# A change to a kernel

A Trainium2 kernel in raw Bass. Each change is traced through the code before it is run; then its result is given, and at the end why.

## The inputs

From the reference program:

~~~python
D_MODEL = 1024
BATCH = 1
SEQ = 512
DEPTH = 1
D_MIX = D_MODEL
HEAD_SIZE = 64
RWKV_DIM = D_MIX // 2
RWKV_HEADS = RWKV_DIM // HEAD_SIZE
POOL_DIM = D_MIX - RWKV_DIM
POOL_WINDOWS = (2, 4, 8, 16)
POOL_GROUPS = len(POOL_WINDOWS)
POOL_GROUP_DIM = POOL_DIM // POOL_GROUPS
DECAY_LORA = max(32, int(round(1.8 * D_MODEL ** 0.5 / 32)) * 32)
AAA_LORA = max(32, int(round(1.8 * D_MODEL ** 0.5 / 32)) * 32)
GATE_LORA = max(32, int(round(0.6 * D_MODEL ** 0.8 / 32)) * 32)
N_DIR = 2
RWKV_IN = 3 * RWKV_DIM + N_DIR * DECAY_LORA + N_DIR * AAA_LORA + GATE_LORA
D_IN = RWKV_IN + POOL_DIM
RWKV_SPLITS = (RWKV_DIM, 2 * RWKV_DIM, 3 * RWKV_DIM,
               3 * RWKV_DIM + N_DIR * DECAY_LORA,
               3 * RWKV_DIM + N_DIR * DECAY_LORA + N_DIR * AAA_LORA)
GN_EPS = 64e-5
RMS_EPS = 1e-5
N_KEYS = 128
N_EXPERTS = N_KEYS * N_KEYS
PEER_HEADS = 8
PEER_TOPK = 16
PEER_QDIM = 256
PEER_KHALF = PEER_QDIM // 2
PEER_BLOCK = 128
CHUNK = 64
N_PREV_CHUNKS = 8
def setup_inputs(seed=0):
    out = dict(first_inputs(seed))
    for name, value in second_inputs(seed + 1).items():
        if name != "x":
            out[name + "_2"] = value
    return out
def setup_inputs(seed=0):
    import zlib
    import numpy as np
    out = dict(_drawn_inputs(seed))
    spreads = {}
    factors = {'k_k': 3.299,
     'ln_x_w': 3.224,
     'ln_x_b': 3.119,
     'n1_g_2': 5.155,
     'n2_g_2': 5.327,
     'rel_bias_2': 4.732,
     'n3_g_2': 7.283,
     'nf_g_2': 2.781}
    for name, (base, spread) in spreads.items():
        noise = np.random.default_rng([zlib.crc32(name.encode()), seed]).standard_normal(out[name].shape)
        drawn = base * np.exp(spread * noise) if base else spread * noise
        out[name] = __import__('jax').numpy.asarray(drawn.astype(out[name].dtype))
    for name, factor in factors.items():
        out[name] = (out[name] * factor).astype(out[name].dtype)
    return out
~~~

## The kernel

This version passes the check below. Parts that the changes do not touch are left out, as marked.

~~~python
import numpy as np
from contextlib import ExitStack
import concourse.bass as bass
from concourse import mybir
F32 = mybir.dt.float32
F32R = mybir.dt.float32r
U32 = mybir.dt.uint32
ALU = mybir.AluOpType
ACT = mybir.ActivationFunctionType
AX = mybir.AxisListType
P = 128
T = 512
TT = T // P
D = 1024
KD = D // P
HEAD = 64
PAIRS = 4
# ... lines 18 to 22 left out
RMS_EPS1 = 1e-5
RMS_EPS2 = 1e-6
N_KEYS = 128
TOPK = 16
PH = 8
SLOTS = PH * TOPK
D_FF = 2816
KF = D_FF // P
# ... lines 31 to 33 left out
DS = bass.ds
B_R, B_K, B_V, B_WD, B_AD, B_GD, B_POOL, N_IN1 = 0, 4, 8, 12, 13, 14, 16, 20
N_SHIFT = 16
GATE_REST = 32
C_QA, C_KA, C_VA, C_QB, C_KB, C_VB, C_QI, C_KI, C_WI, C_GA, C_GB, N_IN2 = 0, 4, 8, 12, 16, 17, 18, 22, 23, 24, 32, 40
# ... lines 39 to 56 left out
class Signals:
    def __init__(self, nc, ctx):
        self.nc, self.used = nc, []
        ctx.callback(self.close)
# ... lines 61 to 66 left out
class Own:
    def __init__(self, eng, sem, base=0):
        self.eng, self.sem, self.base, self.n = eng, sem, base, 0
    def add(self, ins):
        ins.then_inc(self.sem, 1)
        self.n += 1
    def wait(self, back=0):
        self.eng.wait_ge(self.sem, self.base + (self.n - back))
# ... lines 75 to 77 left out
def hold(eng, sem, value, pace):
    eng.wait_ge(sem, value)
    eng.sem_inc(pace, 1)
def bcast(ap, axis, n):
# ... lines 82 to 105 stand in the diff
        w_hi = ctx.enter_context(nc.sbuf_tensor(f"{tag}_w_hi", [P, SLOT, kt, P], F32R))
        w_lo = ctx.enter_context(nc.sbuf_tensor(f"{tag}_w_lo", [P, SLOT, kt, P], F32R))
        out = ctx.enter_context(nc.psum_tensor(f"{tag}_out", [P, RING, T], F32))
        w_in = [signal(f"{tag}_weights{b}") for b in range(SLOT)]
        rounded = signal(f"{tag}_rounded")
        parted = signal(f"{tag}_parted")
        ev = evacuation
# ... lines 113 to 135 stand in the diff
                    sp.dma_start(raw[:, b % SLOT], source(i * RING + (b + SLOT))).then_inc(w_in[b % SLOT], 16)
# ... lines 137 to 186 stand in the diff
    def scalar(self, nc, act, i, b):
        pass
    def vector(self, nc, dve, i, b):
        xb = at_block(self.x, i * RING + b)
# ... lines 191 to 213 stand in the diff
    def scalar(self, nc, act, i, b):
        if b % 2 == 0:
            n = i * (RING // 2) + b // 2
            for first in (C_GA, C_GB):
                g = at_block(self.pr, n + first)
                ins = nc.scalar.activation(g, g, ACT.Sigmoid)
            ins.then_inc(self.half, 1)
    def vector(self, nc, dve, i, b):
        if b % 2:
            n = i * (RING // 2) + b // 2
            dve.wait_ge(self.half, n + 1)
            ga, gb = at_block(self.pr, n + C_GA), at_block(self.pr, n + C_GB)
            nc.vector.tensor_tensor(ga, self.out[:, b - 1], ga, ALU.mult)
# ... lines 227 to 243 stand in the diff
                nc.scalar.activation(sq[:, k], x[:, k], ACT.Square).then_inc(squared, 1)
# ... lines 245 to 254 stand in the diff
                if k % 2:
                    pe.wait_ge(own, 1 + (k + 1) // 2)
                else:
# ... lines 258 to 269 stand in the diff
            for k in range(1, KD, 2):
                nc.vector.tensor_tensor(sq[:, k], x[:, k], x[:, k], ALU.mult).then_inc(own, 1)
            dve.wait_ge(rooted, 1)
# ... lines 273 to 284 stand in the diff
        rest = ctx.enter_context(nc.sbuf_tensor("shift_rest", [P, N_SHIFT], F32))
        q = ctx.enter_context(nc.sbuf_tensor("shift_sum", [P, 4, T], F32))
        factors, kept, added, put, own, pace = (
            signal(f"shift_{n}") for n in ("factors", "kept", "added", "put", "own", "pace"))
        rounds = N_SHIFT // 4
        block = ctx.enter_context(nc.Block())
# ... lines 291 to 293 left out
        def _(dve):
# ... lines 295 to 298 left out
            nc.vector.tensor_scalar(rest[:, :], rest[:, :], -1.0, 1.0, ALU.mult, ALU.add).then_inc(factors, 1)
            with dve.Fori(0, rounds) as i:
                for b in range(4):
                    n = 4 * i + b
                    dve.wait_ge(kept, n + 1)
                    nc.vector.scalar_tensor_tensor(out=q[:, b], in0=cols(n, 0), scalar=mu0[:, DS(n, 1)], in1=q[:, b],
                                                   op0=ALU.mult, op1=ALU.add).then_inc(own, 1)
                for b in range(4):
                    n = 4 * i + b
                    dve.wait_ge(own, n + 4)
                    nc.vector.scalar_tensor_tensor(out=q[:, b], in0=cols(n, 2), scalar=mu1[:, DS(n, 1)], in1=q[:, b],
                                                   op0=ALU.mult, op1=ALU.add).then_inc(added, 1)
# ... lines 311 to 322 left out
def rwkv_operands(nc, q, lora, vec, consts, ar, bk, kk, kd_sum, w_end):
    with ExitStack() as ctx:
        signal = Signals(nc, ctx)
        omk = ctx.enter_context(nc.sbuf_tensor("omk", [P, PAIRS], F32))
        nrm = ctx.enter_context(nc.sbuf_tensor("nrm", [P, T], F32))
        sq = ctx.enter_context(nc.sbuf_tensor("kk_sq", [P, PAIRS, T], F32))
# ... lines 329 to 348 left out
        own = signal("operands_own")
        reset = consts("reset")
        block = ctx.enter_context(nc.Block())
# ... lines 352 to 443 left out
        signal = Signals(nc, ctx)
        def sb(name, *shape):
            return ctx.enter_context(nc.sbuf_tensor(name, [P, 2, PAIRS, *shape], F32))
# ... lines 447 to 460 left out
        own = signal("rec_own")
# ... lines 462 to 471 left out
        for e, name, last in (("a", "WideU", "N2T"), ("v", "WideA", "Y")):
# ... lines 473 to 479 left out
            def _(dve):
                for w in (Vw, Bw, Kw, Aw, Uw, MTw):
                    nc.vector.memset(w[:, :, :, :], 0.0)
            @block.gpsimd
            def _(pool):
                for w in (a_w, b_w, k_w, v_w, Sw, S):
                    nc.gpsimd.memset(w[:, :, :, :], 0.0)
        block = ctx.enter_context(nc.Block())
# ... lines 488 to 711 left out
        signal = Signals(nc, ctx)
# ... lines 713 to 724 left out
        scaled = signal("pool_scaled")
        stored = signal("pool_stored")
        own = signal("pool_own")
        block = ctx.enter_context(nc.Block())
        @block.sync
        def _(sp):
            sp.dma_start(w_sb[:, :, :], pool_w.rearrange("p (g n) -> p g n", g=4)).then_inc(got, 16)
            sp.dma_start(ic[:, :, :], inv_counts.rearrange("p (g n) -> p g n", g=4)).then_inc(got, 16)
            sp.wait_ge(scaled, 4)
            sp.dma_start(y_dram, mixed[:, :, :].rearrange("p g t -> p (g t)")).then_inc(stored, 16)
            sp.wait_ge(stored, 16)
        @block.scalar
        def _(act):
            act.wait_ge(own, 1)
            nc.scalar.copy(wide[:, :, pad:pad + T], p[:, B_POOL:B_POOL + 4, 1:T + 1]).then_inc(padded, 1)
            for g in range(4):
                act.wait_ge(mixed_s, g + 1)
                nc.scalar.activation(mixed[:, g], out[:, g], ACT.Copy, scale=scale[:, g:g + 1]).then_inc(scaled, 1)
# ... lines 743 to 759 left out
        def _(pe):
            pe.wait_ge(got, 32)
            for g in range(4):
                pe.wait_ge(pooled_s, g + 1)
                nc.tensor.matmul(out[:, g], w_sb[:, g], pooled[:, g], start=True, stop=True).then_inc(mixed_s, 1)
def gate_and_bonus(nc, q, kd_sum, g_up, r_k, consts, v, gate_dram, bonus_dram):
    with ExitStack() as ctx:
        signal = Signals(nc, ctx)
# ... lines 768 to 779 left out
        own = signal("gb_own")
        block = ctx.enter_context(nc.Block())
        @block.sync
        def _(sp):
            sp.dma_start(up[:, :, :], g_up.rearrange("p (a n) -> p a n", a=2)).then_inc(got, 16)
            sp.wait_ge(made, PAIRS)
            sp.dma_start(gate_dram, gate[:, :, :].rearrange("p a t -> p (a t)")).then_inc(stored, 16)
            sp.wait_ge(bonuses, PAIRS)
            sp.dma_start(bonus_dram, rk[:, :, :].rearrange("p a t -> p (a t)")).then_inc(stored, 16)
            sp.wait_ge(stored, 32)
        @block.scalar
        def _(act):
            nc.scalar.activation(q[:, B_GD:B_GD + 2], q[:, B_GD:B_GD + 2], ACT.Sigmoid).then_inc(sig, 1)
            nc.scalar.copy(v[:, :, :], q[:, B_V:B_V + PAIRS])
            for p in range(PAIRS):
                act.wait_ge(gates, p + 1)
                nc.scalar.copy(gate[:, p], out[:, 0, p]).then_inc(made, 1)
# ... lines 797 to 809 left out
        def _(dve):
            for p in range(PAIRS):
                nc.vector.scalar_tensor_tensor(out=rk[:, p], in0=q[:, B_R + p], scalar=r_k[:, p:p + 1], in1=kd_sum[:, p],
                                               op0=ALU.mult, op1=ALU.mult).then_inc(rks, 1)
            for p in range(PAIRS):
                dve.wait_ge(sums, p + 1)
                nc.vector.tensor_tensor(rk[:, p], out[:, 1, p], q[:, B_V + p], ALU.mult).then_inc(bonuses, 1)
def head_norm(nc, o, lnw, lnb, consts, saved, y):
    with ExitStack() as ctx:
        signal = Signals(nc, ctx)
        c = ctx.enter_context(nc.sbuf_tensor("centred", [P, PAIRS, T], F32))
        sq = ctx.enter_context(nc.sbuf_tensor("centred_sq", [P, PAIRS, T], F32))
        gate = ctx.enter_context(nc.sbuf_tensor("gate_again", [P, PAIRS, T], F32))
        bonus = ctx.enter_context(nc.sbuf_tensor("bonus_again", [P, PAIRS, T], F32))
        epst = ctx.enter_context(nc.sbuf_tensor("gn_eps", [P, 1], F32))
        out = ctx.enter_context(nc.psum_tensor("gn_out", [P, 2, PAIRS, T], F32))
        got = signal("saved_in")
        added = signal("directions_added")
# ... lines 828 to 831 left out
        own = signal("gn_own")
        block = ctx.enter_context(nc.Block())
        @block.sync
        def _(sp):
            for dst, src in ((gate[:, :, :], saved[0]), (bonus[:, :, :], saved[1]), (y[:, PAIRS:2 * PAIRS], saved[2])):
                sp.dma_start(dst, src.rearrange("p (a t) -> p a t", a=PAIRS)).then_inc(got, 16)
            sp.wait_ge(got, 48)
        @block.tensor
        def _(pe):
            for p in range(PAIRS):
                pe.wait_ge(added, p + 1)
                nc.tensor.matmul(out[:, 0, p], consts("heads"), o[:, 0, p], start=True, stop=True).then_inc(means, 1)
            for p in range(PAIRS):
                pe.wait_ge(squares, p + 1)
                nc.tensor.matmul(out[:, 1, p], consts("heads"), sq[:, p], start=True, stop=True).then_inc(variances, 1)
        @block.scalar
        def _(act):
            act.wait_ge(own, 1)
            for p in range(PAIRS):
                act.wait_ge(variances, p + 1)
                nc.scalar.activation(sq[:, p], out[:, 1, p], ACT.Sqrt, bias=epst[:, 0:1], scale=1.0 / HEAD).then_inc(roots, 1)
# ... lines 853 to 872 left out
def turn(nc, tag, pairs, ident, width=P):
    groups = len(pairs)
    with ExitStack() as ctx:
        signal = Signals(nc, ctx)
# ... lines 877 to 879 left out
        block = ctx.enter_context(nc.Block())
        @block.tensor
        def _(pe):
            for g, (srcs, _) in enumerate(pairs):
                if g >= 4:
                    pe.wait_ge(taken[g % 2], (g - 4) // 2 + 1)
                for j, s in enumerate(srcs):
                    mm = nc.tensor.transpose(out[:, g % 4, j, :], s, ident)
                mm.then_inc(turned, 1)
# ... lines 889 to 905 left out
        signal = Signals(nc, ctx)
        def sb(name, *shape, dt=F32):
            return ctx.enter_context(nc.sbuf_tensor(name, [P, *shape], dt))
# ... lines 909 to 918 left out
        part = sb("cand_part", 2, PH, TOPK, dt=U32)
# ... lines 920 to 936 left out
        total = ctx.enter_context(nc.psum_tensor("expert_total", [P, 2, T], F32))
        keys_in, scored, copied, routed, shifted, exped, own, pace = map(signal, (
            "keys_in", "scores_ready", "scores_copied", "tile_routed", "gate_shifted", "gate_exped", "route_own", "pace"))
# ... lines 940 to 944 left out
        rounds = SLOTS // ROUND
        per_segment = rounds // SEGMENTS
        groups = SLOTS // SLOTS_IN_GROUP
        block = ctx.enter_context(nc.Block())
        @block.sync
        def _(sp):
            sp.dma_start(kT[:, :, :], keys.rearrange("p (a n) -> p a n", n=P)).then_inc(keys_in, 16)
# ... lines 952 to 1051 left out
                def step(ins):
                    ins.then_inc(own, 1)
                    n[0] += 1
                    hold(dve, own, t * per + n[0], pace)
# ... lines 1056 to 1149 left out
        signal = Signals(nc, ctx)
        out = ctx.enter_context(nc.psum_tensor(f"{tag}_back", [P, 4, T], F32))
        turned = signal(f"{tag}_back_turned")
        added = signal(f"{tag}_back_added")
        block = ctx.enter_context(nc.Block())
        @block.tensor
        def _(pe):
            for k in range(KD):
                if k >= 4:
                    pe.wait_ge(added, k - 3)
                for t in range(TT):
                    mm = nc.tensor.transpose(out[:, k % 4, t * P:(t + 1) * P], tok[:, t, k * P:(k + 1) * P], ident)
                mm.then_inc(turned, 1)
        @block.vector
        def _(dve):
            for k in range(KD):
                dve.wait_ge(turned, k + 1)
                nc.vector.tensor_tensor(x[:, k], out[:, k % 4], x[:, k], ALU.add).then_inc(added, 1)
def rope(nc, pr, swap, tables):
    with ExitStack() as ctx:
        signal = Signals(nc, ctx)
# ... lines 1171 to 1175 left out
        free = signal("rope_free")
        own = signal("rope_own")
        rounds = 5
        first = (C_QB, C_QI)
        block = ctx.enter_context(nc.Block())
# ... lines 1181 to 1183 left out
        def _(sp):
            sp.dma_start(tab[:, :, :], tables.rearrange("p (a t) -> p a t", a=2)).then_inc(got, 16)
        @block.tensor
        def _(pe):
            with pe.Fori(0, rounds) as i:
                for b in range(2):
                    pe.wait_ge(free, 2 * i + b + 1)
                    nc.tensor.matmul(out[:, b], swap, blk(b, i), start=True, stop=True).then_inc(swapped, 1)
# ... lines 1192 to 1206 left out
        signal = Signals(nc, ctx)
# ... lines 1208 to 1214 left out
        added = signal("index_added")
        own = signal("index_own")
        pace = signal("index_pace")
        units = [(t, h) for h in range(8) for t in range(1, TT)]
        block = ctx.enter_context(nc.Block())
        @block.tensor
        def _(pe):
            for n, (t, h) in enumerate(units):
                if n >= 4:
                    pe.wait_ge(relus, n - 3)
                rows = slice(HEAD * (h % 2), HEAD * (h % 2) + HEAD)
                keys = P * (t + 1)
                nc.tensor.matmul(out[:, n % 4, 0:keys], pr[rows, C_QI + h // 2, t * P:(t + 1) * P], pr[rows, C_KI, 0:keys],
                                 start=True, stop=True).then_inc(dots, 1)
        @block.scalar
        def _(act):
            for n, (t, h) in enumerate(units):
                act.wait_ge(dots, n + 1)
                if n >= 4:
                    act.wait_ge(added, n - 3)
                keys = P * (t + 1)
                nc.scalar.activation(relu[:, n % 4, 0:keys], out[:, n % 4, 0:keys], ACT.Relu, scale=HEAD ** -0.5).then_inc(relus, 1)
# ... lines 1237 to 1274 left out
def attention(nc, tag, q_of, k_of, v_of, bias_of, ident, o):
    SB, PB = 4, 4
    with ExitStack() as ctx:
        signal = Signals(nc, ctx)
        qs = ctx.enter_context(nc.sbuf_tensor(f"{tag}_q", [P, T], F32))
        ks = ctx.enter_context(nc.sbuf_tensor(f"{tag}_k", [P, T], F32))
        vs = ctx.enter_context(nc.sbuf_tensor(f"{tag}_v", [P, TT, P], F32))
        prob = ctx.enter_context(nc.sbuf_tensor(f"{tag}_p", [P, SB, T], F32))
        pT = ctx.enter_context(nc.sbuf_tensor(f"{tag}_pT", [P, 2, T], F32))
        mx = ctx.enter_context(nc.sbuf_tensor(f"{tag}_mx", [P, SB], F32))
        nm = ctx.enter_context(nc.sbuf_tensor(f"{tag}_nm", [P, SB], F32))
        sm = ctx.enter_context(nc.sbuf_tensor(f"{tag}_sm", [P, SB], F32))
        rc = ctx.enter_context(nc.sbuf_tensor(f"{tag}_rc", [P, SB], F32))
        s_ps = ctx.enter_context(nc.psum_tensor(f"{tag}_s_ps", [P, PB, T], F32))
        t_ps = ctx.enter_context(nc.psum_tensor(f"{tag}_t_ps", [P, 2, T], F32))
        o_ps = ctx.enter_context(nc.psum_tensor(f"{tag}_o_ps", [P, T], F32))
        def sem(name):
            return signal(f"{tag}_{name}")
        qk_in, v_in, scored, biased, shifted, exped, normed = map(
            sem, ("qk_in", "v_in", "scored", "biased", "shifted", "exped", "normed"))
        turned, taken, summed, stored, own, pace = map(sem, ("turned", "taken", "summed", "stored", "own", "pace"))
        units = [(hh, t) for hh in range(2) for t in range(TT)]
        NU = len(units)
        block = ctx.enter_context(nc.Block())
# ... lines 1299 to 1312 left out
        def _(pe):
            pe.sem_inc(turned, SB)
            pe.sem_inc(summed, 2)
            with pe.Fori(0, PAIRS) as i:
                pe.wait_ge(qk_in, i + 1)
                for step in range(NU + 3):
# ... lines 1319 to 1327 left out
                    if 2 <= step < NU + 2:
# ... lines 1329 to 1332 left out
                        for j in range(t + 1):
                            mm = nc.tensor.transpose(t_ps[:, u % 2, j * P:(j + 1) * P], prob[:, u % SB, j * P:(j + 1) * P], ident)
                        mm.then_inc(turned, 1)
                    if 3 <= step:
# ... lines 1337 to 1343 left out
                        for j in range(t + 1):
                            mm = nc.tensor.matmul(o_ps[rows, t * P:(t + 1) * P], vs[:, j, rows], pT[:, u % 2, j * P:(j + 1) * P],
# ... lines 1346 to 1348 left out
        def _(act):
            act.sem_inc(taken, 2)
            act.sem_inc(stored, 1)
            with act.Fori(0, PAIRS) as i:
                for step in range(NU + 2):
                    if step < NU:
# ... lines 1355 to 1358 left out
                        nc.scalar.activation(prob[:, u % SB, 0:keys], prob[:, u % SB, 0:keys], ACT.Exp,
                                             bias=nm[:, u % SB:u % SB + 1], accum_out=sm[:, u % SB:u % SB + 1]).then_inc(exped, 1)
# ... lines 1361 to 1370 left out
        def _(dve):
            dve.sem_inc(biased, PB)
            per = 2 * NU
            with dve.Fori(0, PAIRS) as i:
                n = 0
                for step in range(NU + 1):
# ... lines 1377 to 1391 left out
                    if 1 <= step:
# ... lines 1393 to 1397 left out
                        nc.vector.reciprocal(rc[:, c], sm[:, c]).then_inc(own, 1)
                        n += 1
                        dve.wait_ge(own, per * i + n)
                        nc.vector.tensor_scalar(prob[:, u % SB, 0:keys], prob[:, u % SB, 0:keys], rc[:, c], None,
                                                ALU.mult).then_inc(normed, 1)
                assert n == per
def load(nc, tag, *copies):
    with ExitStack() as ctx:
        signal = Signals(nc, ctx)
        got = signal(f"{tag}_loaded")
        block = ctx.enter_context(nc.Block())
        @block.sync
        def _(sp):
            for dst, src in copies:
                sp.dma_start(dst, src).then_inc(got, 16)
            sp.wait_ge(got, 16 * len(copies))
def parts(nc, ctx, tag, blocks):
    return [ctx.enter_context(nc.sbuf_tensor(f"{tag}_{n}", [P, blocks, T], F32R)) for n in ("hi", "lo")]
def swiglu_ffn(nc, tag, x, weight, consts, w_in, w_out):
    with ExitStack() as ctx:
# ... lines 1418 to 1428 stand in the diff
            for j, b in enumerate(blocks)]
def build(nc, io):
    out = io["out"]
# ... lines 1432 to 1435 left out
    with ExitStack() as whole:
        const_sb = whole.enter_context(nc.sbuf_tensor("const_sb", [P, N_CONST], F32))
        vec_sb = whole.enter_context(nc.sbuf_tensor("vec_sb", [P, N_VEC], F32))
        def consts(name):
            at, n = C_AT[name]
            return const_sb[:, at:at + n]
        def vec(name):
            at, n = V_AT[name]
            return vec_sb[:, at:at + n]
        x = whole.enter_context(nc.sbuf_tensor("x", [P, KD, T], F32))
        load(nc, "start", (const_sb[:, :], io["consts"]), (vec_sb[:, :], io["vec"]), (x[:, :, :], x_in))
        with ExitStack() as s1:
            ar = s1.enter_context(nc.sbuf_tensor("ar", [P, 2, 2, PAIRS, T], F32))
            bk = s1.enter_context(nc.sbuf_tensor("bk", [P, 2, 2, PAIRS, T], F32))
            v = s1.enter_context(nc.sbuf_tensor("v_kept", [P, PAIRS, T], F32))
            w_end = s1.enter_context(nc.sbuf_tensor("w_end", [P, 2, NCHUNK, PAIRS], F32))
# ... lines 1452 to 1460 stand in the diff
                with nc.sbuf_tensor("kd_sum", [P, PAIRS, T], F32) as kd_sum:
                    with nc.sbuf_tensor("kk", [P, PAIRS, T], F32) as kk, nc.sbuf_tensor("lora", [P, 2, PAIRS * P], F32) as lora:
                        load(nc, "lora", (lora[:, :, :], io["lora"].rearrange("p (a n) -> p a n", a=2)))
                        rwkv_operands(nc, q, lora, vec, consts, ar, bk, kk, kd_sum, w_end)
                    gate_and_bonus(nc, q, kd_sum, io["g_up"], vec("r_k"), consts, v, gate_dram, bonus_dram)
            o = ar[:, :, 0]
            recurrence(nc, ar, bk, v, w_end, consts, o)
# ... lines 1468 to 1487 stand in the diff
                return s3.enter_context(nc.sbuf_tensor(name, shape, dt))
            pr = sb("pr", [P, N_IN2, T])
            va, vb, wi = sb("va_tok", [P, TT, PAIRS * P]), sb("vb_tok", [P, TT, P]), sb("wi_tok", [P, TT, 8])
# ... lines 1491 to 1498 stand in the diff
            blk = lambda b: pr[:, b, :].rearrange("p a t -> p (a t)")
            with nc.sbuf_tensor("toeplitz", [P, 8, T], F32) as toe:
                line = io["bias_line"]
                L = line.shape[1]
# ... lines 1503 to 1505 left out
                load(nc, "bias", (toe[:, :, :], bass.AP(lines.tensor, P - 1, [[L - 1, P], [P * L, 8], [1, T]])))
                with nc.Block() as block:
                    @block.vector
                    def _(dve):
                        nc.vector.memset(toe[0:HEAD, :, T - HEAD:T], NEG)
# ... lines 1511 to 1514 left out
            with nc.sbuf_tensor("mask_b", [P, TT, T], F32) as m:
                index_mask(nc, pr, wi, m)
                attention(nc, "attb", lambda i: blk(DS(i + C_QB, 1)), lambda i: pr[:, C_KB, :],
                          lambda i: vb[:, :, :], lambda i, hh, t: m[:, t, 0:P * (t + 1)], consts("ident"), ob)
# ... lines 1519 to 1533 stand in the diff
    head, tok = n // HEAD, n % HEAD
    same = head[:, None] == head[None, :]
    near = (tok[:, None] // SUB) == (tok[None, :] // SUB)
    low = same & (tok[:, None] > tok[None, :])
# ... lines 1538 to 1546 left out
    parts = {
# ... lines 1548 to 1555 left out
    consts = np.concatenate([np.asarray(parts[k], np.float32) for k, _ in CONSTS], axis=1)
# ... lines 1557 to 1565 left out
        for half, sign in ((0, -1), (1, 1)):
# ... lines 1567 to 1577 left out
def _layout(inp):
    a = {k: np.asarray(v) for k, v in inp.items()}
    one = {k: v[0] for k, v in a.items() if v.ndim > 1}
    consts, inv_counts, rope = _shape_constants()
    rw = 12 * P + 2 * P + P + GATE_REST
    w_in = one["w_in"]
    w_in1 = np.concatenate([_widen(w_in[:, :rw], N_SHIFT * P), w_in[:, rw:]], axis=1)
    mu = _widen(one["shift_mu"], N_SHIFT * P)
    vectors = dict(norm1=one["norm1_w"], mu0=mu[0], mu1=mu[1], w0=one["w0"], a0=one["a0"], k_k=one["k_k"], k_a=one["k_a"],
                   r_k=one["r_k"], lnw=one["ln_x_w"], lnb=one["ln_x_b"], pool_scale=one["pool_scale"], norm2=one["norm2_w"],
                   norm_f=a["norm_f_w"], n1=one["n1_g_2"], n2=one["n2_g_2"], n3=one["n3_g_2"], nf=a["nf_g_2"])
    io = {
# ... lines 1590 to 1622 left out
    io = {k: nc.dram_tensor(f"in_{k}", v.shape, mybir.dt.from_np(v.dtype), kind="ExternalInput").ap() for k, v in arrays.items()}
# ... lines 1624 to 1628 left out
~~~

## The check

Each version is built for the chip and then run in the instruction-level simulator with its race detector on. The run must end, and the outputs must be finite and agree with the reference within bounds. A version can fail by a data race, a semaphore race, a deadlock, NaN or inf, wrong values, a read of memory that it has not written, or a refusal by the build. The simulator fills memory that was never written with NaN and refuses most reads of bytes that still belong to an earlier tile.

## Change 1, to the kernel above

~~~diff
--- before.py
+++ after.py
@@ -82,24 +82,18 @@
     dims = [list(x) for x in ap.ap]
     dims.insert(axis, [0, n])
     return bass.AP(ap.tensor, ap.offset, dims)
-def split(nc, tag, src, hi, lo):
-    with ExitStack() as ctx:
-        signal = Signals(nc, ctx)
-        rounded = signal(f"{tag}_rounded")
-        block = ctx.enter_context(nc.Block())
-        n = src.shape[1]
-        @block.scalar
-        def _(act):
-            for k in range(n):
-                nc.scalar.copy(hi[:, k], src[:, k]).then_inc(rounded, 1)
-        @block.vector
-        def _(dve):
-            for k in range(n):
-                dve.wait_ge(rounded, k + 1)
-                nc.vector.tensor_tensor(lo[:, k], src[:, k], hi[:, k].bitcast(F32), ALU.subtract)
 RING = 4
 SLOT = 2
-def gemm(nc, tag, w, kt, rhs, nblocks, evacuation):
+class Operand:
+    def __init__(self, hi, lo, src=None, weight=None):
+        self.hi, self.lo, self.src, self.weight = hi, lo, src, weight
+class Norm:
+    def __init__(self, nc, ctx, tag, x, weight, ones, eps, normed=None, sq=None):
+        def sb(name, *dims):
+            return ctx.enter_context(nc.sbuf_tensor(f"{tag}_{name}", [P, *dims], F32))
+        self.x, self.weight, self.ones, self.eps, self.normed = x, weight, ones, eps, normed
+        self.sq, self.rstd, self.epst = sb("sq", KD, T) if sq is None else sq, sb("rstd", T), sb("eps", 1)
+def gemm(nc, tag, w, kt, operands, nblocks, evacuation, norm=None):
     with ExitStack() as ctx:
         signal = Signals(nc, ctx)
         raw = ctx.enter_context(nc.sbuf_tensor(f"{tag}_w", [P, SLOT, kt, P], F32))
@@ -113,23 +107,47 @@
         ev.out, ev.done, ev.free, ev.own, ev.half = out, signal(f"{tag}_products"), signal(f"{tag}_banks_free"), signal(
             f"{tag}_own"), signal(f"{tag}_half")
         done = ev.done
+        size = 2 if kt <= 8 else 6
+        pieces = [slice(k, min(k + size, kt)) for k in range(0, kt, size)]
+        last = len(pieces) - 1
+        piece_in = [signal(f"{tag}_piece{q}") for q in range(last)] + [w_in[0]]
+        piece_rounded, piece_parted, x_rounded, x_parted = (
+            signal(f"{tag}_{n}") for n in ("piece_rounded", "piece_parted", "x_rounded", "x_parted"))
+        if norm:
+            total = ctx.enter_context(nc.psum_tensor(f"{tag}_total", [P, T], F32))
+            squared, squared_p, added, summed, rooted, scaled = (
+                signal(f"{tag}_{n}") for n in ("squared", "squared_p", "added", "summed", "rooted", "scaled"))
         rounds = nblocks // RING
-        assert rounds * RING == nblocks and rounds > 1
+        assert rounds * RING == nblocks and rounds > 1 and SLOT == 2
         block = ctx.enter_context(nc.Block())
         def source(n):
             return w[DS(n * P, P), :].rearrange("p (k n) -> p k n", n=P)
-        def turns(eng, start, step):
-            for b in range(SLOT):
-                start(b)
-            with eng.Fori(0, rounds - 1) as i:
+        def turns(eng, start, step, first_turn=None):
+            start()
+            if first_turn:
+                first_turn()
+            with eng.Fori(1 if first_turn else 0, rounds - 1) as i:
                 for b in range(RING):
                     step(i, b, True)
             for b in range(RING):
                 step(rounds - 1, b, b + SLOT < RING)
+        def part(high):
+            for q, piece in enumerate(pieces):
+                if operands[0].src is not None:
+                    for k in range(piece.start, piece.stop):
+                        high(operands[0], k, k)
+                high(None, q, None)
+            for o, operand in enumerate(operands[1:]):
+                if operand.src is not None:
+                    for k in range(kt):
+                        high(operand, k, (o + 1) * kt + k)
+            high(None, None, None)
         @block.sync
         def _(sp):
-            def first(b):
-                sp.dma_start(raw[:, b], source(b)).then_inc(w_in[b], 16)
+            def first():
+                for q, piece in enumerate(pieces):
+                    sp.dma_start(raw[:, 0, piece], source(0)[:, piece]).then_inc(piece_in[q], 16)
+                sp.dma_start(raw[:, 1], source(1)).then_inc(w_in[1], 16)
             def step(i, b, more):
                 if more:
                     sp.wait_ge(parted, RING * i + b + 1)
@@ -137,50 +155,152 @@
             turns(sp, first, step)
         @block.tensor
         def _(pe):
-            with pe.Fori(0, rounds) as i:
-                for b in range(RING):
+            def products(i, b, first_turn=False):
+                if first_turn and b == 0:
+                    pe.wait_ge(ev.free, 1)
+                else:
                     pe.wait_ge(parted, RING * i + b + 1)
                     pe.wait_ge(ev.free, RING * i + b + 1)
-                    hi, lo = rhs(b)
-                    s = b % SLOT
-                    for k in range(kt):
-                        nc.tensor.matmul(out[:, b], w_hi[:, s, k], hi[:, k], start=(k == 0), stop=False)
-                        nc.tensor.matmul(out[:, b], w_hi[:, s, k], lo[:, k], start=False, stop=False)
-                        mm = nc.tensor.matmul(out[:, b], w_lo[:, s, k], hi[:, k], start=False, stop=(k == kt - 1))
-                    mm.then_inc(done, 1)
+                operand = operands[b % len(operands)]
+                hi, lo = operand.hi, operand.lo
+                s = b % SLOT
+                for k in range(kt):
+                    if first_turn and b == 0 and k % size == 0:
+                        q = k // size
+                        if q < last:
+                            pe.wait_ge(piece_parted, q + 1)
+                        else:
+                            pe.wait_ge(parted, 1)
+                    if first_turn and b < len(operands) and operand.src is not None:
+                        pe.wait_ge(x_parted, b * kt + k + 1)
+                    nc.tensor.matmul(out[:, b], w_hi[:, s, k], hi[:, k], start=(k == 0), stop=False)
+                    nc.tensor.matmul(out[:, b], w_hi[:, s, k], lo[:, k], start=False, stop=False)
+                    mm = nc.tensor.matmul(out[:, b], w_lo[:, s, k], hi[:, k], start=False, stop=(k == kt - 1))
+                mm.then_inc(done, 1)
+            for b in range(RING):
+                products(0, b, True)
+                if norm and b == 1:
+                    pe.wait_ge(added, KD - 1)
+                    nc.tensor.matmul(total[:, :], norm.ones, norm.sq[:, 0], start=True, stop=True).then_inc(summed, 1)
+            with pe.Fori(1, rounds) as i:
+                for b in range(RING):
+                    products(i, b)
+        @block.gpsimd
+        def _(pool):
+            if norm:
+                for k in range(0, KD, 2):
+                    nc.gpsimd.tensor_tensor(norm.sq[:, k], norm.x[:, k], norm.x[:, k], ALU.mult).then_inc(squared_p, 1)
         @block.scalar
         def _(act):
             def high(n, turn):
                 act.wait_ge(w_in[n % SLOT], 16 * turn)
                 nc.scalar.copy(w_hi[:, n % SLOT], raw[:, n % SLOT]).then_inc(rounded, 1)
+            def first_high(operand, k, _):
+                if operand is None and k is None:
+                    high(1, 1)
+                elif operand is None:
+                    act.wait_ge(piece_in[k], 16)
+                    nc.scalar.copy(w_hi[:, 0, pieces[k]], raw[:, 0, pieces[k]]).then_inc(
+                        piece_rounded if k < last else rounded, 1)
+                elif operand.weight is None:
+                    nc.scalar.copy(operand.hi[:, k], operand.src[:, k]).then_inc(x_rounded, 1)
+                else:
+                    nc.scalar.activation(operand.hi[:, k], operand.src[:, k], ACT.Copy,
+                                         scale=operand.weight[:, k:k + 1]).then_inc(x_rounded, 1)
+            def start():
+                act.sem_inc(ev.free, RING)
+                part(first_high)
+                if norm:
+                    for k in range(1, KD, 2):
+                        nc.scalar.activation(norm.sq[:, k], norm.x[:, k], ACT.Square).then_inc(squared, 1)
             def step(i, b, more):
                 act.wait_ge(done, RING * i + b + 1)
                 ev.scalar(nc, act, i, b)
                 if more:
                     high(b + SLOT, i * (RING // SLOT) + (b // SLOT + 2))
-            act.sem_inc(ev.free, RING)
-            turns(act, lambda b: high(b, 1), step)
+            def first_turn():
+                for b in range(2):
+                    act.wait_ge(done, b + 1)
+                    high(b + SLOT, 2)
+                act.wait_ge(scaled, 1)
+                act.wait_ge(summed, 1)
+                nc.scalar.activation(norm.rstd[:, :], total[:, :], ACT.Sqrt, bias=norm.epst[:, 0:1],
+                                     scale=1.0 / D).then_inc(rooted, 1)
+                for b in range(2):
+                    ev.scalar(nc, act, 0, b)
+                for b in range(2, RING):
+                    step(0, b, True)
+            turns(act, start, step, first_turn if norm else None)
         @block.vector
         def _(dve):
             def low(n, count):
                 dve.wait_ge(rounded, count)
                 nc.vector.tensor_tensor(w_lo[:, n % SLOT], raw[:, n % SLOT], w_hi[:, n % SLOT].bitcast(F32),
                                         ALU.subtract).then_inc(parted, 1)
+            def first_low(operand, k, count):
+                if operand is None and k is None:
+                    low(1, 2)
+                elif operand is None:
+                    dve.wait_ge(*((piece_rounded, k + 1) if k < last else (rounded, 1)))
+                    nc.vector.tensor_tensor(w_lo[:, 0, pieces[k]], raw[:, 0, pieces[k]], w_hi[:, 0, pieces[k]].bitcast(F32),
+                                            ALU.subtract).then_inc(piece_parted if k < last else parted, 1)
+                else:
+                    dve.wait_ge(x_rounded, count + 1)
+                    hi = operand.hi[:, k].bitcast(F32)
+                    if operand.weight is None:
+                        ins = nc.vector.tensor_tensor(operand.lo[:, k], operand.src[:, k], hi, ALU.subtract)
+                    else:
+                        ins = nc.vector.scalar_tensor_tensor(out=operand.lo[:, k], in0=operand.src[:, k],
+                                                             scalar=operand.weight[:, k:k + 1], in1=hi,
+                                                             op0=ALU.mult, op1=ALU.subtract)
+                    ins.then_inc(x_parted, 1)
+            def start():
+                if norm:
+                    nc.vector.memset(norm.epst[:, :], norm.eps).then_inc(scaled, 1)
+                part(first_low)
+                if norm:
+                    n, sq = 0, norm.sq
+                    for width in (4, 2, 1):
+                        if width == 4:
+                            dve.wait_ge(squared_p, KD // 2)
+                            dve.wait_ge(squared, KD // 2)
+                        for k in range(width):
+                            nc.vector.tensor_tensor(sq[:, k], sq[:, k], sq[:, k + width], ALU.add).then_inc(added, 1)
+                            n += 1
+                        if width > 1:
+                            dve.wait_ge(added, n)
             def step(i, b, more):
                 dve.wait_ge(done, RING * i + b + 1)
                 ev.vector(nc, dve, i, b)
                 if more:
                     low(b + SLOT, RING * i + (b + SLOT + 1))
-            turns(dve, lambda b: low(b, b + 1), step)
+            def first_turn():
+                for b in range(2):
+                    low(b + SLOT, b + SLOT + 1)
+                dve.wait_ge(rooted, 1)
+                nc.vector.reciprocal(norm.rstd[:, :], norm.rstd[:, :]).then_inc(scaled, 1)
+                dve.wait_ge(scaled, 2)
+                for b in range(2):
+                    dve.wait_ge(done, b + 1)
+                    ev.vector(nc, dve, 0, b)
+                for b in range(2, RING):
+                    low(b + SLOT, b + SLOT + 1)
+                    dve.wait_ge(done, b + 1)
+                    ev.vector(nc, dve, 0, b)
+                    if norm.normed is not None:
+                        for k in range((b - 2) * KD // 2, (b - 1) * KD // 2):
+                            nc.vector.scalar_tensor_tensor(out=norm.normed[:, k], in0=norm.x[:, k], scalar=norm.weight[:, k:k + 1],
+                                                           in1=norm.rstd[:, :], op0=ALU.mult, op1=ALU.mult)
+            turns(dve, start, step, first_turn if norm else None)
 def at_block(x, n):
     return x[:, DS(n, 1), :].rearrange("p a t -> p (a t)")
-class Keep:
-    def __init__(self, dst):
-        self.dst = dst
+class Scale:
+    def __init__(self, dst, scale):
+        self.dst, self.factor = dst, scale
     def scalar(self, nc, act, i, b):
-        nc.scalar.copy(self.dst(i * RING + b), self.out[:, b]).then_inc(self.free, 1)
+        pass
     def vector(self, nc, dve, i, b):
-        pass
+        nc.vector.tensor_tensor(self.dst(i * RING + b), self.out[:, b], self.factor, ALU.mult).then_inc(self.free, 1)
 class AddTo:
     def __init__(self, x, scale=1.0):
         self.x, self.scale = x, scale
@@ -191,23 +311,29 @@
         nc.vector.scalar_tensor_tensor(out=xb, in0=self.out[:, b], scalar=float(self.scale), in1=xb,
                                        op0=ALU.mult, op1=ALU.add).then_inc(self.free, 1)
 class Swiglu:
-    def __init__(self, hi, lo, silu, product):
-        self.hi, self.lo, self.silu, self.product = hi, lo, silu, product
+    def __init__(self, hi, lo, silu, product, scale):
+        self.hi, self.lo, self.silu, self.product, self.factor = hi, lo, silu, product, scale
     def scalar(self, nc, act, i, b):
         if b % 2 == 0:
-            act.wait_ge(self.free, RING * i + b + 1)
-            nc.scalar.activation(self.silu[:, b // 2], self.out[:, b], ACT.Silu).then_inc(self.half, 1)
+            act.wait_ge(self.free, RING * i + (RING + b + 1))
+            silu = self.silu[:, b // 2]
+            nc.scalar.activation(silu, silu, ACT.Silu).then_inc(self.half, 1)
     def vector(self, nc, dve, i, b):
-        if b % 2:
-            n, j = i * (RING // 2) + b // 2, b // 2
+        n, j = i * (RING // 2) + b // 2, b // 2
+        if b % 2 == 0:
+            nc.vector.tensor_tensor(self.silu[:, j], self.out[:, b], self.factor, ALU.mult).then_inc(self.free, 1)
+        else:
+            product = self.product[:, j]
             dve.wait_ge(self.half, n + 1)
-            nc.vector.tensor_tensor(self.product[:, j], self.silu[:, j], self.out[:, b], ALU.mult).then_inc(self.free, 2)
+            nc.vector.tensor_tensor(product, self.out[:, b], self.silu[:, j], ALU.mult).then_inc(self.free, 1)
             dve.wait_ge(self.free, RING * i + (RING + b + 1))
+            nc.vector.tensor_tensor(product, product, self.factor, ALU.mult).then_inc(self.own, 1)
+            dve.wait_ge(self.own, n * 3 + 1)
             hi = at_block(self.hi, n)
-            nc.vector.tensor_copy(hi, self.product[:, j]).then_inc(self.own, 1)
-            dve.wait_ge(self.own, n * 2 + 1)
-            nc.vector.tensor_tensor(at_block(self.lo, n), self.product[:, j], hi.bitcast(F32), ALU.subtract).then_inc(self.own, 1)
-            dve.wait_ge(self.own, n * 2 + 2)
+            nc.vector.tensor_copy(hi, product).then_inc(self.own, 1)
+            dve.wait_ge(self.own, n * 3 + 2)
+            nc.vector.tensor_tensor(at_block(self.lo, n), product, hi.bitcast(F32), ALU.subtract).then_inc(self.own, 1)
+            dve.wait_ge(self.own, n * 3 + 3)
 class Merge:
     def __init__(self, m, pr):
         self.m, self.pr = m, pr
@@ -227,17 +353,15 @@
             nc.vector.tensor_tensor(gb, self.out[:, b], gb, ALU.mult).then_inc(self.free, 2)
             dve.wait_ge(self.free, RING * i + (RING + b + 1))
             nc.vector.tensor_tensor(at_block(self.m, n), ga, gb, ALU.add)
-def rmsnorm(nc, tag, x, weight, ones, eps, out=None, parts=None):
+def rmsnorm(nc, tag, x, weight, ones, eps):
     with ExitStack() as ctx:
         signal = Signals(nc, ctx)
         sq = ctx.enter_context(nc.sbuf_tensor(f"{tag}_sq", [P, KD, T], F32))
         rstd = ctx.enter_context(nc.sbuf_tensor(f"{tag}_rstd", [P, T], F32))
         epst = ctx.enter_context(nc.sbuf_tensor(f"{tag}_eps", [P, 1], F32))
         total = ctx.enter_context(nc.psum_tensor(f"{tag}_total", [P, T], F32))
-        squared, summed, rooted, own, normed, rounded = (
-            signal(f"{tag}_{n}") for n in ("squared", "summed", "rooted", "own", "normed", "rounded"))
+        squared, summed, rooted, own = (signal(f"{tag}_{n}") for n in ("squared", "summed", "rooted", "own"))
         block = ctx.enter_context(nc.Block())
-        dst = sq if out is None else out
         @block.scalar
         def _(act):
             for k in range(0, KD, 2):
@@ -245,10 +369,6 @@
             act.wait_ge(summed, 1)
             act.wait_ge(own, 1)
             nc.scalar.activation(rstd[:, :], total[:, :], ACT.Sqrt, bias=epst[:, 0:1], scale=1.0 / D).then_inc(rooted, 1)
-            if parts:
-                for k in range(KD):
-                    act.wait_ge(normed, k + 1)
-                    nc.scalar.copy(parts[0][:, k], dst[:, k]).then_inc(rounded, 1)
         @block.tensor
         def _(pe):
             for k in range(KD):
@@ -258,12 +378,6 @@
                     pe.wait_ge(squared, k // 2 + 1)
                 mm = nc.tensor.matmul(total[:, :], ones, sq[:, k], start=(k == 0), stop=(k == KD - 1))
             mm.then_inc(summed, 1)
-        @block.gpsimd
-        def _(pool):
-            if parts:
-                for k in range(1, KD, 2):
-                    pool.wait_ge(rounded, k + 1)
-                    nc.gpsimd.tensor_tensor(parts[1][:, k], dst[:, k], parts[0][:, k].bitcast(F32), ALU.subtract)
         @block.vector
         def _(dve):
             nc.vector.memset(epst[:, :], eps).then_inc(own, 1)
@@ -273,12 +387,8 @@
             nc.vector.reciprocal(rstd[:, :], rstd[:, :]).then_inc(own, 1)
             dve.wait_ge(own, 2 + KD // 2)
             for k in range(KD):
-                nc.vector.scalar_tensor_tensor(out=dst[:, k], in0=x[:, k], scalar=weight[:, k:k + 1],
-                                               in1=rstd[:, :], op0=ALU.mult, op1=ALU.mult).then_inc(normed, 1)
-            if parts:
-                for k in range(0, KD, 2):
-                    dve.wait_ge(rounded, k + 1)
-                    nc.vector.tensor_tensor(parts[1][:, k], dst[:, k], parts[0][:, k].bitcast(F32), ALU.subtract)
+                nc.vector.scalar_tensor_tensor(out=x[:, k], in0=x[:, k], scalar=weight[:, k:k + 1],
+                                               in1=rstd[:, :], op0=ALU.mult, op1=ALU.mult)
 def token_shift(nc, p, mu0, mu1):
     with ExitStack() as ctx:
         signal = Signals(nc, ctx)
@@ -1418,11 +1528,11 @@
         a = parts(nc, ctx, f"{tag}_a", KF)
         with ExitStack() as inner:
             h = parts(nc, inner, f"{tag}_h", KD)
-            rmsnorm(nc, f"{tag}_norm", x, weight, consts("ones"), RMS_EPS2, parts=h)
+            norm = Norm(nc, inner, f"{tag}_norm", x, weight, consts("ones"), RMS_EPS2)
             silu = inner.enter_context(nc.sbuf_tensor(f"{tag}_silu", [P, 2, T], F32))
             product = inner.enter_context(nc.sbuf_tensor(f"{tag}_product", [P, 2, T], F32))
-            gemm(nc, f"{tag}_in", w_in, KD, lambda b: h, 2 * KF, Swiglu(*a, silu, product))
-        gemm(nc, f"{tag}_out", w_out, KF, lambda b: a, KD, AddTo(x, 0.5))
+            gemm(nc, f"{tag}_in", w_in, KD, [Operand(*h, x, weight)], 2 * KF, Swiglu(*a, silu, product, norm.rstd[:, :]), norm)
+        gemm(nc, f"{tag}_out", w_out, KF, [Operand(*a)], KD, AddTo(x, 0.5))
 def token_groups(src, blocks, dst):
     n = dst.shape[-1]
     return [([src[:, b, t * P:(t + 1) * P] for t in range(TT)], dst[:, :, j * P:min(n, (j + 1) * P)])
@@ -1452,9 +1562,10 @@
             with nc.sbuf_tensor("p_in", [P, N_IN1, T + 2], F32) as p:
                 with ExitStack() as s0:
                     h = parts(nc, s0, "h1", KD)
-                    rmsnorm(nc, "norm1", x, vec("norm1"), consts("ones"), RMS_EPS1, parts=h)
-                    gemm(nc, "w_in", io["w_in"], KD, lambda b: h, N_IN1,
-                         Keep(lambda n: p[:, DS(n, 1), 1:T + 1].rearrange("p a t -> p (a t)")))
+                    norm = Norm(nc, s0, "norm1", x, vec("norm1"), consts("ones"), RMS_EPS1,
+                                sq=ar[:, 0].rearrange("p a b t -> p (a b) t"))
+                    gemm(nc, "w_in", io["w_in"], KD, [Operand(*h, x, vec("norm1"))], N_IN1,
+                         Scale(lambda n: p[:, DS(n, 1), 1:T + 1].rearrange("p a t -> p (a t)"), norm.rstd[:, :]), norm)
                 token_shift(nc, p, vec("mu0"), vec("mu1"))
                 pool_branch(nc, p, io["pool_w"], io["inv_counts"], vec("pool_scale"), pool_dram)
                 q = p[:, :, 1:T + 1]
@@ -1468,20 +1579,20 @@
             y = s1.enter_context(nc.sbuf_tensor("y", [P, 2 * PAIRS, T], F32))
             head_norm(nc, o, vec("lnw"), vec("lnb"), consts, (gate_dram, bonus_dram, pool_dram), y)
             y_parts = parts(nc, s1, "y", 2 * PAIRS)
-            split(nc, "y", y, *y_parts)
-            gemm(nc, "w_out", io["w_out"], KD, lambda b: y_parts, KD, AddTo(x))
+            gemm(nc, "w_out", io["w_out"], KD, [Operand(*y_parts, y)], KD, AddTo(x))
         with ExitStack() as s2:
             h_tok = s2.enter_context(nc.sbuf_tensor("h_tok", [P, TT, D], F32))
             qT = s2.enter_context(nc.sbuf_tensor("qT", [P, 2 * PH, T], F32))
             with ExitStack() as s0:
                 h2 = s0.enter_context(nc.sbuf_tensor("h2", [P, KD, T], F32))
                 h = parts(nc, s0, "h2", KD)
-                rmsnorm(nc, "norm2", x, vec("norm2"), consts("ones"), RMS_EPS1, out=h2, parts=h)
-                gemm(nc, "wq", io["peer_wq"], KD, lambda b: h, 2 * PH, Keep(lambda n: at_block(qT, n)))
+                norm = Norm(nc, s0, "norm2", x, vec("norm2"), consts("ones"), RMS_EPS1, normed=h2)
+                gemm(nc, "wq", io["peer_wq"], KD, [Operand(*h, x, vec("norm2"))], 2 * PH,
+                     Scale(lambda n: at_block(qT, n), norm.rstd[:, :]), norm)
                 turn(nc, "h", token_groups(h2, range(KD), h_tok), consts("ident"))
             peer(nc, h_tok, qT, io["peer_keys"], consts, io["peer_u"], io["peer_v"])
             add_turned(nc, "peer", x, h_tok, consts("ident"))
-            rmsnorm(nc, "norm_f", x, vec("norm_f"), consts("ones"), RMS_EPS1, out=x)
+            rmsnorm(nc, "norm_f", x, vec("norm_f"), consts("ones"), RMS_EPS1)
         swiglu_ffn(nc, "ffn1", x, vec("n1"), consts, io["ffn1_w_in"], io["ffn1_w_out"])
         with ExitStack() as s3:
             def sb(name, shape, dt=F32):
@@ -1491,8 +1602,9 @@
             oa, ob = sb("oa", [P, PAIRS, T]), sb("ob", [P, PAIRS, T])
             with ExitStack() as s0:
                 h = parts(nc, s0, "h3", KD)
-                rmsnorm(nc, "n2", x, vec("n2"), consts("ones"), RMS_EPS2, parts=h)
-                gemm(nc, "w_in2", io["w_in_2"], KD, lambda b: h, N_IN2, Keep(lambda n: at_block(pr, n)))
+                norm = Norm(nc, s0, "n2", x, vec("n2"), consts("ones"), RMS_EPS2)
+                gemm(nc, "w_in2", io["w_in_2"], KD, [Operand(*h, x, vec("n2"))], N_IN2,
+                     Scale(lambda n: at_block(pr, n), norm.rstd[:, :]), norm)
             rope(nc, pr, consts("swap"), io["rope"])
             turn(nc, "values", token_groups(pr, range(C_VA, C_VA + 4), va) + token_groups(pr, [C_VB], vb)
                  + token_groups(pr, [C_WI], wi), consts("ident"))
@@ -1519,15 +1631,12 @@
             merged = sb("merged", [P, KD, T])
             with ExitStack() as s0:
                 a_parts, b_parts = parts(nc, s0, "oa", PAIRS), parts(nc, s0, "ob", PAIRS)
-                split(nc, "oa", oa, *a_parts)
-                split(nc, "ob", ob, *b_parts)
-                gemm(nc, "branches", io["w_branches"], PAIRS, lambda b: b_parts if b % 2 else a_parts, 2 * KD,
+                gemm(nc, "branches", io["w_branches"], PAIRS, [Operand(*a_parts, oa), Operand(*b_parts, ob)], 2 * KD,
                      Merge(merged, pr))
             m_parts = parts(nc, s3, "merged", KD)
-            split(nc, "merged", merged, *m_parts)
-            gemm(nc, "w_out2", io["w_out_2"], KD, lambda b: m_parts, KD, AddTo(x))
+            gemm(nc, "w_out2", io["w_out_2"], KD, [Operand(*m_parts, merged)], KD, AddTo(x))
         swiglu_ffn(nc, "ffn2", x, vec("n3"), consts, io["ffn2_w_in"], io["ffn2_w_out"])
-        rmsnorm(nc, "nf", x, vec("nf"), consts("ones"), RMS_EPS2, out=x)
+        rmsnorm(nc, "nf", x, vec("nf"), consts("ones"), RMS_EPS2)
         load(nc, "result", (out, x[:, :, :].rearrange("p k t -> p (k t)")))
 def _shape_constants():
     n = np.arange(P)
~~~

### Trace

**Step 1. The hunks in order.**
- `split` goes. `Operand` and `Norm` come (`sq` 16 KiB unless given, `rstd` 2 KiB, `eps`).
- `gemm`: weight block 0 is cut into pieces. New semaphores are `piece*`, `x_rounded`, `x_parted`, `squared`, `squared_p`, `added`, `summed`, `rooted`, `scaled`. New PSUM bank `total`. `turns` gains `first_turn`.
- `Keep` becomes `Scale` (VectorE). `Swiglu` evacuates with VectorE, then does Silu in SBUF. Its `free` and `own` counts change.
- `rmsnorm` loses `out` and `parts` and writes `x`.
- Callers build `Norm` and `Operand`. The first `sq` aliases `ar[:, 0]`.

**Step 2. Weight pieces.** For kt=8, size is 2, there are four pieces, and last=3. `piece_in` is three new semaphores plus `w_in[0]`. The last piece brings `w_in[0]` to 16, block 2 to 32, block 4 to 48. `high(b + SLOT, i * 2 + (b // 2 + 2))` asks for 32 at b=0 and 48 at b=2 of round 0, which agrees. `rounded` is 1 after the last piece and 2 after block 1, and `parted` is likewise. For kt=22 the pieces are 6, 6, 6, 4; for kt=4 they are 2, 2. SP overwrites `raw[:, 0]` after `parted` 1. The earlier piece reads sit before it on VectorE's queue, strict FIFO in the Trainium skill's PSUM page, and each VectorE piece follows its ScalarE copy through `piece_rounded`, the last through `rounded`.

**Step 3. Operand parts.** ScalarE and VectorE both walk `part` in one order. PE waits `x_parted >= b * kt + k + 1`. For the branches gemm, b=1, k=0 gives 5, the first `lo` of the second operand. With one operand, b=1 reuses parts whose eighth wait block 0 already passed. FFN-out has `src` None, and its operand was filled in the earlier gemm's block.

**Step 4. The sum of squares.** GpSimd writes k=0,2,4,6 and ScalarE 1,3,5,7, both in SBUF. VectorE waits for 4 and 4, adds four (`added` 4), waits 4, adds two (6), waits 6, adds one (7). PE waits `KD - 1` = 7, then reads `sq[:, 0]` into `total`, a separate bank; 4+1 banks fit in 8. Could the Sqrt read `epst` too early? `act.wait_ge(scaled, 1)` follows the memset. VectorE's reciprocal raises `scaled` to 2 and waits 2 before any factor read.

**Step 5. Space.** The largest formable sum is around w_in2: x 16, pr 80, va 8, vb 2, oa and ob 16, h 32, sq 16, rstd 2, weights 24, about 196 KiB, plus constants of unprinted width. The skill's SBUF page gives about 208 KiB usable. The exact total cannot be formed. The ffn-in sum is 16+88+32+16+2+8+24 = 186 KiB plus the same constants, so it is smaller.

**Step 6. First turn with `Scale`.** ScalarE waits done 1 and 2, does `high(2)` and `high(3)` (`rounded` 4), writes the root, then enters `step(0, 2)`: done 3, an empty `ev.scalar`, `high(4)`, so `rounded` is 5. VectorE does `low(2,3)`, `low(3,4)`, the reciprocal, evacuates 0 and 1, then `low(4,5)`, which waits for `rounded` 5. ScalarE delivers that without needing VectorE, because PE's block 2 needs only `parted` 3 and `free` 3. Block 4 in slot 0 is rewritten only after done 3. The order moves, so w_in and wq run through this turn. The extra `normed` loops cover k 0..3 and 4..7.

**Step 7. First turn with `Swiglu`.** Here `ev.scalar` is not empty. Does it need something that VectorE has not yet reached?
- Start: `act.sem_inc(ev.free, RING)` gives `free`=4, and `rounded`=4 follows `high(3)`.
- VectorE, b=0: the product with the factor goes to `silu[:, 0]`, `free`=5.
- ScalarE, `ev.scalar(nc, act, 0, 0)`: `wait_ge(self.free, RING * i + (RING + b + 1))` is 5, passes, `half`=1. b=1 does nothing.
- VectorE, b=1: waits `half` 1, `free`=6, waits 6, then `own` 1, 2, 3. All pass.
- ScalarE, `step(0, 2, True)`: done 3 is reached. `ev.scalar(…, 0, 2)` waits for `free` >= 0 + 4 + 2 + 1 = 7. `high(4, 3)` comes only after it.
- VectorE, `for b in range(2, RING)`: at b=2 the first line is `low(b + SLOT, b + SLOT + 1)` = `low(4, 5)`, which waits for `rounded` >= 5. The evacuation that makes `free` 7 comes after it.

`rounded` stands at 4, and its fifth increment is `high(4, …)` on ScalarE, behind the wait for 7. `free` stands at 6, and its seventh increment is `ev.vector(nc, dve, 0, 2)`, behind the wait for 5. Does any other instruction raise either? `rounded` belongs to ScalarE's copies, and `free` to VectorE's evacuations after the initial 4. PE raises only `done` and `summed`. The two engines wait on each other for ever.

**Step 8. Is the cycle absent from the ordinary loop?** The VectorE `step` evacuates b first, then calls `low(b + SLOT, …)`. At b=2 `free` rises before the wait for `rounded`, so the steady rounds are sound. Only the hand-ordered first turn puts `low` ahead of the evacuation.

**Step 9. Remaining places.** `own` counts `n * 3 + 1..3` match three increments per pair. The `silu` and `product` slots are reused only after those waits. `Merge` and `AddTo` have no norm and keep the old turn. The `ar[:, 0]` alias is finished with when the gemm ends, before `ar` is next named. `scalar_tensor_tensor` and the evacuations have at most one PSUM tensor input. The final `rmsnorm` updates `x` per block in place, after the squares were summed.

**Step 10. Weighing.** The space sum is open but plausible, and no unordered access appeared on the way. The cycle in step 7 does not depend on timing: any schedule reaches it in ffn1's input gemm, after the w_in, w_out and wq gemms have run. The forecast is a hang there, with ScalarE waiting for `free` 7 and VectorE for `rounded` 5.

Verdict before the run: it deadlocks (chance of passing: 3 in 100).

### Result

The version deadlocked.

~~~text
DeadlockException: Deadlock detected!
simulate(): machine quiescent with 10 timeline(s) still parked — deadlock:
  Core 0: ACT waits for DVE, DVE waits for ACT.
  The program has branches, so an instruction said to be still to come may never run.
  Core 0: ACT is stuck at I-5988 (Activation, kernel.py:320): ffn1_in_banks_free (Sem105) is 6 and must be >= 7. DVE I-6115 (TensorTensor, kernel.py:324) would add 1, but comes 1 instruction after I-6113, where DVE is stuck; 9 more instructions would add to it.
  Core 0: DVE is stuck at I-6113 (TensorTensor, kernel.py:238): ffn1_in_rounded (Sem102) is 4 and must be >= 5. ACT I-5990 (TensorCopy, kernel.py:197) would add 1, but comes 1 instruction after I-5988, where ACT is stuck; 7 more instructions would add to it.
  Core 0: PL is stuck at I-6263 (EventSemaphore, just before kernel.py:65): barrier_Pool_Activation_PE_DVE_SP_gather (Sem96) is 0 and must be >= 4. SP I-6260 (Drain, just after kernel.py:154) would add 1, but comes 13 instructions after I-11478, where SP is stuck; 131 more instructions would add to it.
  Core 0: PE is stuck at I-5833 (EventSemap
~~~

## Trying a fix

Step 7 found this fault: ScalarE's stuck activation is `step(0, 2, True)` wanting `ffn1_in_banks_free` 7 with 6 present, and VectorE's stuck subtract is `low(4, 5)` wanting `ffn1_in_rounded` 5 with 4 present. Evacuating before `low`, as `step` does, breaks the cycle.

~~~diff
--- before.py
+++ after.py
@@ -285,7 +285,7 @@
                     ev.vector(nc, dve, 0, b)
                 for b in range(2, RING):
-                    low(b + SLOT, b + SLOT + 1)
                     dve.wait_ge(done, b + 1)
                     ev.vector(nc, dve, 0, b)
+                    low(b + SLOT, b + SLOT + 1)
                     if norm.normed is not None:
                         for k in range((b - 2) * KD // 2, (b - 1) * KD // 2):
~~~

After `done` 3, VectorE evacuates bank 2 and raises `free` to 7. ScalarE then gives `half` 2 and `rounded` 5, so `low(4, 5)` passes; b=3 follows with `rounded` 6. No count changes and no space is added. `w_lo` is still rewritten only after its reader is done. The remaining risk is a fault in the parts after ffn1's first turn, which never ran: the branches gemm or wrong values. Chance of passing: 88 in 100.

The patched version passed the check.

The pass confirms that evacuating before `low` ends the deadlock and that the check finds no second fault behind it; the patched version was not run on a chip. The patch cures the fault. It gives up the head start of `low` over the evacuation of banks 2 and 3, in the gemms with `Scale` too. Calling `high` before `ev.scalar` for those banks in ScalarE's `first_turn` would be another place to mend; no run tested it.

## Why change 1 failed

No wait may stand ahead of the increment that another engine needs before it can meet that wait. The rule comes from the code's own waits. The Trainium skill's page on hangs names an unsatisfiable set of semaphore waits as a cause, so a chip would hang too (not run). Before the change every round called `ev.vector` before `low`, and `Swiglu.scalar` waited only for `RING * i + b + 1`, which in round 0 the initial `RING` already met.

The trace in hindsight. The forecast was right, and step 7 decided it. Step 8 foresaw the order that the patched version restores, and step 6 explains why the gemms with `Scale` pass the same turn. The open space sum of step 5 is settled: the whole program was built, since the message comes from the simulator. For the accesses closed in steps 3, 4 and 9, the patched version, which keeps those lines, is the evidence under the race detector; the failing run stopped in ffn1's input gemm.

To carry over. When a first round is written out by hand for two engines, walk it with every evacuation class that uses it: an order that works while the ScalarE part is empty can close a cycle once that part waits for VectorE's evacuation ahead of the copy that VectorE waits for.
